# A change to a kernel

A Trainium2 kernel in Tile for eight cores. Each change is traced through the code before it is run; then its result is given, and at the end why.

## The inputs

From the reference program:

~~~python
D_MODEL = 1024
BATCH = 1
SEQ = 256
DEPTH = 2
GRID_W = 64
NA_HEADS = 8
NA_HEAD_DIM = 64
NA_WIDTH = NA_HEADS * NA_HEAD_DIM
NA_KH_MAX = 8
NA_KW = 16
FN_GROUPS = 8
FN_GROUP_DIM = 64
FN_WIDTH = FN_GROUPS * FN_GROUP_DIM
LRU_BLOCKS = 8
LRU_BLOCK_DIM = 64
LRU_WIDTH = LRU_BLOCKS * LRU_BLOCK_DIM
LRU_C = 8.0
CONV_W = 4
CONV_PAD_LEFT = 2
N_BRANCH = 3
BRANCH_WIDTH = 512
SPLITS = [NA_WIDTH, 2 * NA_WIDTH, 3 * NA_WIDTH, 3 * NA_WIDTH + FN_WIDTH,
          3 * NA_WIDTH + FN_WIDTH + LRU_WIDTH, 3 * NA_WIDTH + FN_WIDTH + 2 * LRU_WIDTH]
IN_COLS = 3 * NA_WIDTH + FN_WIDTH + 2 * LRU_WIDTH + N_BRANCH * D_MODEL
D_FF = 3 * D_MODEL
N_EXPERTS = 8
TOP_K = 2
D_FF_EXPERT = D_FF // TOP_K
N_DENSE = (DEPTH + 1) // 2
N_MOE = DEPTH // 2
RMS_EPS = 1e-6
kernel_name = 'hybrid_na_fnet_rglru_moe_encoder'
_drawn_inputs = setup_float32
def setup_float32(seed: int = 0) -> dict:
    key = jax.random.key(0)
    ks = jax.random.split(key, 24)
    f32 = jnp.float32
    def nrm(kk, shape, scale):
        return jax.random.normal(kk, shape, f32) * scale
    a_c = jax.random.uniform(ks[11], (DEPTH, 2, LRU_WIDTH), f32, 0.9, 0.999)
    a_base = a_c ** (1.0 / LRU_C)
    lru_lambda = jnp.log(a_base) - jnp.log1p(-a_base)
    return {
        'x': nrm(ks[0], (BATCH, SEQ, D_MODEL), 1.0),
        'norm_mix_g': 1.0 + nrm(ks[1], (DEPTH, D_MODEL), 0.02),
        'w_in': nrm(ks[2], (DEPTH, D_MODEL, IN_COLS), D_MODEL ** -0.5),
        'b_in': nrm(ks[3], (DEPTH, IN_COLS), 0.02),
        'na_rpb': nrm(ks[4], (DEPTH, NA_HEADS, 2 * NA_KH_MAX - 1, 2 * NA_KW - 1), 0.02),
        'conv_w': nrm(ks[5], (DEPTH, CONV_W, LRU_WIDTH), CONV_W ** -0.5),
        'conv_b': nrm(ks[6], (DEPTH, LRU_WIDTH), 0.02),
        'lru_wa': nrm(ks[7], (DEPTH, 2, LRU_BLOCKS, LRU_BLOCK_DIM, LRU_BLOCK_DIM), LRU_BLOCK_DIM ** -0.5),
        'lru_ba': nrm(ks[8], (DEPTH, 2, LRU_WIDTH), 0.02),
        'lru_wx': nrm(ks[9], (DEPTH, 2, LRU_BLOCKS, LRU_BLOCK_DIM, LRU_BLOCK_DIM), LRU_BLOCK_DIM ** -0.5),
        'lru_bx': nrm(ks[10], (DEPTH, 2, LRU_WIDTH), 0.02),
        'lru_lambda': lru_lambda,
        'w_branch': nrm(ks[12], (DEPTH, N_BRANCH, BRANCH_WIDTH, D_MODEL), BRANCH_WIDTH ** -0.5),
        'w_out': nrm(ks[13], (DEPTH, D_MODEL, D_MODEL), D_MODEL ** -0.5),
        'norm_ffn_g': 1.0 + nrm(ks[14], (DEPTH, D_MODEL), 0.02),
        'ffn_w_gu': nrm(ks[15], (N_DENSE, D_MODEL, 2 * D_FF), D_MODEL ** -0.5),
        'ffn_w_down': nrm(ks[16], (N_DENSE, D_FF, D_MODEL), D_FF ** -0.5),
        'router_w': nrm(ks[17], (N_MOE, D_MODEL, N_EXPERTS), D_MODEL ** -0.5),
        'moe_w_gu': nrm(ks[18], (N_MOE, N_EXPERTS, D_MODEL, 2 * D_FF_EXPERT), D_MODEL ** -0.5),
        'moe_w_down': nrm(ks[19], (N_MOE, N_EXPERTS, D_FF_EXPERT, D_MODEL), D_FF_EXPERT ** -0.5),
        'final_g': 1.0 + nrm(ks[20], (D_MODEL,), 0.02),
    }
def setup_float32(seed=0):
    import zlib
    import numpy as np
    out = dict(_drawn_inputs(seed))
    spreads = {}
    factors = {'na_rpb': 14.599, 'lru_ba': 26.001, 'lru_bx': 7.631, 'final_g': 8.692}
    for name, (base, spread) in spreads.items():
        noise = np.random.default_rng([zlib.crc32(name.encode()), seed]).standard_normal(out[name].shape)
        drawn = base * np.exp(spread * noise) if base else spread * noise
        out[name] = __import__('jax').numpy.asarray(drawn.astype(out[name].dtype))
    for name, factor in factors.items():
        out[name] = (out[name] * factor).astype(out[name].dtype)
    return out
def setup_inputs():
    return {k: jnp.asarray(v).astype(jnp.bfloat16) for k, v in setup_float32(0).items()}
~~~

## The kernel

This version passes the check below. Parts that the changes do not touch are left out, as marked.

~~~python
import contextlib
import numpy as np
import concourse.bass as bass
from concourse import mybir
BF = mybir.dt.bfloat16
F16 = mybir.dt.float16
F32 = mybir.dt.float32
ALU = mybir.AluOpType
AF = mybir.ActivationFunctionType
RG = [list(range(8))]
ALL = ("core_a", "core_b", "hbm")
CAP = 96
def input_shard_spec():
    return {
        "na_rpb": (None, ALL, None, None),
        "conv_w": (None, None, ALL),
        "conv_b": (None, ALL),
        "lru_wa": (None, None, ALL, None, None),
        "lru_wx": (None, None, ALL, None, None),
        "lru_ba": (None, None, ALL),
        "lru_bx": (None, None, ALL),
# ... lines 22 to 28 stand in the diff
def _tables():
    s = np.arange(256)
    d = np.arange(64)
    cs = np.cos(2 * np.pi * np.outer(s, s) / 256) / 16
    ss = -np.sin(2 * np.pi * np.outer(s, s) / 256) / 16
    cd = np.cos(2 * np.pi * np.outer(d, d) / 64) / 8
    sd = np.sin(2 * np.pi * np.outer(d, d) / 64) / 8
    t = {}
    seq = np.stack([cs, ss], 0).reshape(2, 2, 128, 256)
    t["seq"] = seq.transpose(2, 0, 1, 3).reshape(128, 1024).astype(np.float16)
    cds = np.concatenate([cd, sd], 1)
    p = np.arange(128)
    lt = (p[:, None] < p[None, :]).astype(np.float16)
    t["id"] = np.eye(128, dtype=np.float16)
# ... lines 43 to 51 left out
    t["c16"] = np.concatenate([lt, np.concatenate([cds, cds], 0), ii, sumsel.reshape(128, 64), flip], 1).astype(np.float16)
    g = (p[:, None] % 32 == p[None, :] % 32).astype(np.float32)
    t["c32"] = np.concatenate([np.broadcast_to(np.arange(288), (128, 288)), g], 1).astype(np.float32)
# ... lines 55 to 57 left out
    msk = np.where(ok, 0.0, -1e30).astype(np.float32)
    t["mask"] = np.concatenate([msk, msk], 0)
    oh = np.zeros((8, 128, 16), np.float32)
    for r in range(8):
        oh[r, :, r] = 1
        oh[r, :, 8 + r] = 1
    t["oh"] = oh
    return t
def kernel(tc, ins, outs):
    nc = tc.nc
    out = outs[0]
    T = _tables()
    dr = {k: nc.inline_tensor(v, name="tbl_" + k) for k, v in T.items()}
    pid = nc.partition_id()
    with contextlib.ExitStack() as es:
# ... lines 73 to 79 stand in the diff
            return ap.tile(shape, dt, name=name, tag=tag or name, bufs=bufs)
        def PS(shape=(128, 512), dt=F32):
            return pp.tile(list(shape), dt, name="bank", tag="bank")
        sy, sc, ve, po, pe = nc.sync, nc.scalar, nc.vector, nc.gpsimd, nc.tensor
        def after(dma, inst):
# ... lines 85 to 94 stand in the diff
        wg = [W([128, 8, 3, 128], BF, f"wg{l}") for l in range(2)]
        wb, wo = {}, {}
# ... lines 97 to 148 stand in the diff
        bgr = W([128, 2, 3], BF, "bgr")
        for l in range(2):
# ... lines 151 to 171 stand in the diff
        ve.memset(ones32[:], 1.0)
        half = W([128, 2], F32, "half")
        ve.memset(half[:], -0.5)
        identb = W([128, 128], BF, "identb")
        ve.tensor_copy(identb[:], ident[:])
        gnf = W([128, 8], F32, "gnf")
        ve.tensor_copy(gnf[:], gn[:, 0, :])
        uxp = S([128, 259], F16, "uxp")
        def bcast(*jobs):
            with tc.collective(replica_groups=RG, shared_outs=[j[0] for j in jobs], sems=len(jobs)) as cc:
                incs = []
                for i, (dst, src, pattern, sizes, form) in enumerate(jobs):
                    incs.append(cc.remote_dma_broadcast_einops(dst, src, remote_sem=cc.sems[i], sizes=sizes, **{form: pattern}))
                for i, j in enumerate(jobs):
                    cc.wait_inc(cc.sems[i], incs[i], acquire=[j[0]])
        def r_cols(ssum):
            ms = S([128, 2], F32, "ms")
            ve.tensor_scalar(ms[:], ssum, 1.0 / 1024, 1e-6, ALU.mult, ALU.add)
            rc = S([128, 2], F32, "rc")
            po.tensor_tensor(rc[:], ms[:], half[:], ALU.pow)
            return ms, rc
        def r_row(ms, rc, want_rms):
            dr_ = S([128, 2, 128], F32, "dr")
            for h in range(2):
                ve.tensor_scalar(dr_[:, h, :], ident[:], rc[:, h:h + 1], None, ALU.mult)
            pr = PS()
            pe.matmul(pr[:, 0:256], ones32[:], dr_[:].rearrange("p a b -> p (a b)"), start=True, stop=True)
            r = S([128, 256], F32, "r")
            sc.activation(r[:], pr[:, 0:256], AF.Copy)
            if not want_rms:
                return r, None
            rm_ = S([128, 2], F32, "rmsc")
            ve.tensor_tensor(rm_[:], ms[:], rc[:], ALU.mult)
            dm = S([128, 2, 128], F16, "dm")
            for h in range(2):
                ve.tensor_scalar(dm[:, h, :], ident[:], rm_[:, h:h + 1], None, ALU.mult)
            return r, dm
        def residual(pd, hown, hg, hgs, extra=None):
            x16 = S([128, 256], F16, "x16", bufs=2)
            ve.scalar_tensor_tensor(x16[:], pd, hgs, hg[:], ALU.mult, ALU.add)
            hn = S([128, 256], F32, "hown", bufs=2)
            ve.scalar_tensor_tensor(hn[:], pd, 0.5, hown[:], ALU.mult, ALU.add)
            sq = S([128, 256], BF, "sqo")
            sc.activation(sq[:], hn[:], AF.Square)
            pss = PS()
            for h in range(2):
                pe.matmul(pss[:, h:h + 1], sq[:, h * 128:h * 128 + 128], ones[:, 0:1], start=True, stop=True)
            sso = S([128, 2], F32, "sso")
            ve.tensor_copy(sso[:], pss[:, 0:2])
            xg = S([128, 8, 256], F16, "xg", bufs=2)
# ... lines 222 to 246 stand in the diff
            pc = PS()
            for t in range(4):
# ... lines 249 to 260 stand in the diff
            sc.activation(th[:], tr[:], AF.Tanh, scale=sp4[:, l:l + 1], bias=sp4[:, l:l + 1])
            a2 = S([128, 256], F32, "a2")
            ve.tensor_tensor(a2[:], a[:], a[:], ALU.mult)
# ... lines 264 to 277 stand in the diff
            pS = PS((128, 2, 256))
            for qt in range(2):
                pe.matmul(pS[:, qt, :], qf[0:64, qt * 128:qt * 128 + 128], kg[0:64, :], start=True, stop=True)
            sm = S([128, 2, 256], F32, "sm")
            mx = S([128, 2], F32, "mx")
            for qt in range(2):
                j = 2 - 2 * qt
                ve.tensor_tensor_reduce(sm[:, qt, :], pS[:, qt, :], bias8[:, l, j:j + 4, :].rearrange("p a b -> p (a b)"), 1.0, -3e38, ALU.add, ALU.max, mx[:, qt:qt + 1])
            nm = S([128, 2], F32, "nm")
            ve.tensor_scalar(nm[:], mx[:], -0.125, None, ALU.mult)
            pr_ = S([128, 2, 256], F16, "pr_")
# ... lines 289 to 294 stand in the diff
            po.tensor_scalar(u2[64:128], u2[64:128], 0.044715, 1.0, ALU.mult, ALU.add)
# ... lines 296 to 381 stand in the diff
                s = b * 4 + s4
                for h in range(2):
                    pe.transpose(px[:, s4, h * 128:h * 128 + 128], xt[:, h, s:1024:8], identb[:])
            for s4 in range(4):
                s = b * 4 + s4
                if s4 % 2:
                    sc.activation(xg[:, s, :], px[:, s4, :], AF.Copy, scale=gnf[:, s:s + 1])
                else:
                    ve.tensor_scalar(xg[:, s, :], px[:, s4, :], gnf[:, s:s + 1], None, ALU.mult)
        cwf = W([128, 2, 4], F32, "cwf")
        po.tensor_copy(cwf[:], cw[:])
        cbf = W([128, 2], F32, "cbf")
        po.tensor_copy(cbf[:], cb[:])
        dg = W([128, 2, 4, 128], F16, "dg")
        def make_dg(l, e):
            for t in range(4):
                e.tensor_scalar(dg[0:64, l, t, :], ident[0:64], cwf[0:64, l, t:t + 1], None, ALU.mult)
                e.tensor_scalar(dg[64:128, l, t, :], ident[64:128], cwf[64:128, l, 3 - t:4 - t], None, ALU.mult)
        ve.tensor_copy(wa[0][:, :, 1, :], wa[0][:, :, 0, :])
        make_dg(0, ve)
        po.memset(uxp[:], 0.0)
        bd = W([128, 2, 2, 128], BF, "bd")
        po.memset(bd[:], 0.0)
        for a in range(2):
            po.tensor_copy(bd[a * 64:a * 64 + 64, :, :, a * 64:a * 64 + 64], braw[a * 64:a * 64 + 64])
        lbh = W([128, 3, 2], F32, "lbh")
        po.tensor_scalar(lbh[:], lrp[:], 0.5, None, ALU.mult)
        bgh = W([128, 2, 3], F32, "bgh")
        lf = W([128, 2], F32, "lf")
        po.tensor_copy(lf[:], lrp[:, 0, :])
        neg = W([128, 2], F32, "neg")
        po.tensor_scalar(neg[:], lf[:], -1.0, None, ALU.mult)
# ... lines 414 to 418 left out
        ve.tensor_scalar(den[:], ew[:], 2.0, None, ALU.add)
        ve.reciprocal(den[:], den[:])
# ... lines 421 to 425 left out
        ve.tensor_scalar(poly[:], s2[:], 1.0 / 15, 1.0 / 13, ALU.mult, ALU.add)
        for cc in (11, 9, 7, 5, 3, 1):
            ve.tensor_tensor(poly[:], poly[:], s2[:], ALU.mult)
            ve.tensor_scalar(poly[:], poly[:], 1.0 / cc, None, ALU.add)
# ... lines 430 to 432 left out
        ve.scalar_tensor_tensor(sp4[:], poly[:], 8.0, sp4[:], ALU.mult, ALU.add)
        nsp4 = W([128, 2], F32, "nsp4")
        ve.tensor_scalar(nsp4[:], sp4[:], -1.0, None, ALU.mult)
        brep = W([128, 2, 7, 64], BF, "brep")
        bias8 = W([128, 2, 6, 64], F32, "bias8")
        def prep_layer(l):
            pb = PS()
            for nm, pl in PLACE + [("ux", 1)]:
                pe.matmul(pb[:, pl * 64:pl * 64 + 64], ones[0:1, :], brow[0:1, l, SEG[nm], :], start=True, stop=True)
            sc.activation(brep[:, l].rearrange("p a b -> p (a b)"), pb[:, 0:448], AF.Copy)
            prb = PS((128, 8, 64))
            pe.matmul(prb[:, 0:6, :].rearrange("p a b -> p (a b)"), flip, rb[:, l].rearrange("p a b -> p (a b)"), start=True, stop=True)
            ve.scalar_tensor_tensor(bias8[:, l], prb[:, 0:6, :], 8.0, msk[:].rearrange("p (o c) -> p o c", o=1).to_broadcast([128, 6, 64]), ALU.mult, ALU.add)
        prep_layer(0)
        hown = S([128, 256], F32, "hown", bufs=2)
        px = PS((128, 4, 256), BF)
        for h in range(2):
            pe.transpose(px[:, 0, h * 128:h * 128 + 128], xo[:, h, :], identb[:])
        ve.tensor_copy(hown[:], px[:, 0, :])
        gow = W([128, 2, 2], F32, "gow")
        po.tensor_copy(gow[:], gor[:])
        goh = W([128, 2, 2], F32, "goh")
        po.tensor_scalar(goh[:], gor[:], 0.5, None, ALU.mult)
        po.tensor_scalar(bgh[:], bgr[:], 0.5, None, ALU.mult)
        def make_hg(hown, j, l):
            hg = S([128, 256], F32, "hg")
# ... lines 459 to 534 stand in the diff
        for h in range(2):
            pt = PS((128, 8, 128), F16)
            for s in range(8):
                pe.transpose(pt[:, s, :], xg[:, s, h * 128:h * 128 + 128], ident[:])
            sc.activation(xtok[:, h], pt[:], AF.Copy)
        m8 = S([128, 2, 8], F32, "m8")
        for h in range(2):
            ve.max(m8[:, h, :], lg[:, h, :])
        lo = S([128, 2, 8], F32, "lo")
        ve.tensor_tensor(lo[:], lg[:], oh[:], ALU.mult)
        own = S([128, 2], F32, "own")
        ve.tensor_reduce(own[:], lo[:], axis=mybir.AxisListType.X, op=ALU.add)
        mk = S([128, 2], F16, "mk")
        ve.tensor_tensor(mk[:], own[:], m8[:, :, 1], ALU.is_ge)
        ppos = PS()
        pe.matmul(ppos[:, 0:1], lt, mk[:, 0:1], start=True, stop=True)
        pe.matmul(ppos[:, 1:2], lt, mk[:, 1:2], start=True, stop=False)
        pe.matmul(ppos[:, 1:2], ones[:], mk[:, 0:1], start=False, stop=True)
        pe.matmul(ppos[:, 2:3], ones[:], mk[:, 0:1], start=True, stop=False)
        pe.matmul(ppos[:, 2:3], ones[:], mk[:, 1:2], start=False, stop=True)
# ... lines 555 to 559 left out
        ve.tensor_tensor(rm[:], rc[:], mk[:], ALU.mult)
        d = S([128, 2], F32, "d")
        def combine():
# ... lines 563 to 565 left out
            ve.tensor_tensor(d[:], d[:], rc[:], ALU.mult)
            sc.activation(d[:], d[:], AF.Tanh, scale=0.5)
            ve.tensor_scalar(d[:], d[:], 0.25, 0.25, ALU.mult, ALU.add)
            ve.tensor_tensor(d[:], d[:], mk[:], ALU.mult)
        def gather(c0):
            pg = S([128, 2, CAP], F16, "pg")
            for h in range(2):
                ve.tensor_scalar(pg[:, h, :], iota[:, c0:c0 + CAP], pos[:, h:h + 1], rm[:, h:h + 1], ALU.is_equal, ALU.mult)
            xsel = S([128, 8, CAP], F16, "xsel")
            for b in range(2):
                pxs = PS((128, 4, 128))
                for s4 in range(4):
                    s = 4 * b + s4
                    for h in range(2):
                        pe.matmul(pxs[:, s4, 0:CAP], xtok[:, h, s, :], pg[:, h, :], start=(h == 0), stop=(h == 1))
                if b:
                    sc.activation(xsel[:, 4:8, :], pxs[:, :, 0:CAP], AF.Copy)
# ... lines 583 to 585 left out
        def scatter_matrix(c0):
            pcw = S([128, 2, CAP], F16, "pcw")
            ppc = PS((128, 1024), F16)
            for h in range(2):
                ve.tensor_scalar(pcw[:, h, :], iota[:, c0:c0 + CAP], pos[:, h:h + 1], d[:, h:h + 1], ALU.is_equal, ALU.mult)
                pe.transpose(ppc[0:CAP, h * 128:h * 128 + 128], pcw[:, h, :], ident[:])
# ... lines 592 to 594 left out
        def expert_up(xsel):
            ae = S([128, 12, CAP], F16, "ae")
            for m in range(6):
                pm = PS((128, 4, 128))
                for j in range(4):
                    col = (j // 2) * 1536 + m * 256 + (j % 2) * 128
                    for s in range(8):
                        pe.matmul(pm[:, j, 0:CAP], mgu[:, s, col:col + 128], xsel[:, s, :], start=(s == 0), stop=(s == 7))
                t = S([128, 2, CAP], F16, "te", bufs=2)
                sc.activation(t[:], pm[:, 0:2, 0:CAP], AF.Tanh, scale=0.5)
                g2 = S([128, 2, CAP], F16, "g2", bufs=2)
                ve.scalar_tensor_tensor(g2[:], t[:], 1.0, pm[:, 0:2, 0:CAP], ALU.add, ALU.mult)
                ve.tensor_tensor(ae[:, 2 * m:2 * m + 2, :], g2[:], pm[:, 2:4, 0:CAP], ALU.mult)
            return ae
        def expert_down(ae, pct, e, put):
            ye = S([128, 512], F16, "ye", bufs=2)
            py = PS()
            for i in range(12):
                pe.matmul(py[0:CAP, :], ae[:, i, :], mdn[i][:, e * 512:e * 512 + 512], start=(i == 0), stop=(i == 11))
            sc.activation(ye[0:CAP, 0:256], py[0:CAP, 0:256], AF.Copy)
            ve.tensor_copy(ye[0:CAP, 256:512], py[0:CAP, 256:512])
            for h in range(2):
                pq = PS()
# ... lines 618 to 623 left out
        po.tensor_copy(h16[:], hown[:])
        hres = S([128, 8, 32], F16, "hres")
        bcast((hres[:], h16[:], "R p (S m) -> S p R m", {"m": 32}, "rearrange"))
        ae = expert_up(xsel)
        parts = [S([128, 2, 512], F16, f"part{e}", tag=f"pa{e}") for e in range(2)]
        rcm = S([128, 2, 2, 512], F16, "rcm", tag="rcv")
        def put_copy(e, h, pq):
            if h:
                sc.activation(parts[e][:, h, :], pq[:], AF.Copy)
            else:
                ve.tensor_copy(parts[e][:, h, :], pq[:])
        pz = PS()
        for e in range(2):
            expert_down(ae, pct, e, put_copy)
            bcast((rcm[:, e], parts[e][:], "R (S p) h d -> S (R p) h d", None, "rearrange"))
        for g in range(4):
            for q in range(2):
                pe.matmul(pz[g * 32:g * 32 + 32, q * 128:q * 128 + 128], hres[:, 2 * g + q, :], ident[:], start=(q == 0), stop=False, tile_position=(0, g * 32))
# ... lines 642 to 646 left out
        pn = PS()
        pe.matmul(pn[:, 0:1], grp, zs[:], start=True, stop=True)
        zr = S([128, 1], F32, "zr")
        ve.tensor_scalar(zr[:], pn[:, 0:1], 1.0 / 1024, 1e-6, ALU.mult, ALU.add)
        po.tensor_tensor(zr[:], zr[:], half[:, 0:1], ALU.pow)
        fin = S([128, 256], BF, "fin")
        ve.scalar_tensor_tensor(fin[:], pz[:, 0:256], zr[:], fg[:], ALU.mult, ALU.mult)
        fall = S([128, 8, 256], BF, "fall", tag="mall")
        bcast((fall[:], fin[:], "R p f -> S p R f", None, "repeat"))
        ov = out[0].rearrange("(r m) (g f) -> g m r f", r=8, g=4)
        for g in range(4):
            e = sy if g % 2 else sc
            e.dma_start(out=ov[g], in_=fall[g * 32:g * 32 + 32])
~~~

## The check

Each version is built for the chip and then run in the instruction-level simulator with its race detector on. The run must end, and the outputs must be finite and agree with the reference within bounds. A version can fail by a data race, a semaphore race, a deadlock, NaN or inf, wrong values, a read of memory that it has not written, or a refusal by the build. The simulator fills memory that was never written with NaN and refuses most reads of bytes that still belong to an earlier tile. Tile gives a tile its slot at its first write; tiles of one tag take their slots in the order in which the code first writes them, while other ready work may be reordered; a deadlock over slots is found when the kernel is built.

## Change 1, to the kernel above

~~~diff
--- before.py
+++ after.py
@@ -22,7 +22,7 @@
         "lru_lambda": (None, None, ALL),
         "w_branch": (None, None, None, ALL),
         "w_out": (None, None, ALL),
-        "ffn_w_down": (None, ALL, None),
+        "ffn_w_down": (None, None, ALL),
         "moe_w_gu": (None, ALL, None, None),
         "moe_w_down": (None, ALL, None, None),
     }
@@ -73,7 +73,8 @@
         es.enter_context(nc.allow_non_contiguous_dma(reason="small parameter loads"))
         wp = es.enter_context(tc.sbuf_pool(name="wp", bufs=1))
         ap = es.enter_context(tc.sbuf_pool(name="ap", bufs=1))
-        pp = es.enter_context(tc.psum_pool(name="pp", bufs=8))
+        pp = es.enter_context(tc.psum_pool(name="pp", bufs=7))
+        pw = es.enter_context(tc.psum_pool(name="pw", bufs=1))
         def W(shape, dt, name, tag=None):
             return wp.tile(shape, dt, name=name, tag=tag or name)
         def S(shape, dt, name, bufs=1, tag=None):
@@ -85,10 +86,10 @@
             tc.add_manual_dep(dma.ins, inst.ins.name,
                               mybir.DependencyInfo(mybir.DependencyClass.Sync, mybir.DependencyReason.DATA))
         ident = W([128, 128], F16, "ident")
+        xt = S([128, 2, 1024], BF, "xt", tag="rcv")
+        for h in range(2):
+            sy.dma_start(out=xt[:, h], in_=ins["x"][0, h * 128:h * 128 + 128, :])
         sc.dma_start(out=ident[:], in_=dr["id"][:, :])
-        xt = S([128, 2, 1024], BF, "xt", tag="rcv")
-        for h in range(2):
-            sy.dma_start(out=xt[:, h], in_=ins["x"][0, h * 128:h * 128 + 128, :])
         gn = W([128, 2, 8], BF, "gn")
         sc.dma_start(out=gn[:], in_=ins["norm_mix_g"].rearrange("l (p s) -> p l s", s=8))
         wa = [W([128, 8, 7, 64], BF, f"wa{l}") for l in range(2)]
@@ -97,52 +98,54 @@
         SEG = {"q": 0, "k": 1, "v": 2, "uf": 3, "ux": 4, "ug": 5}
         PLACE = [("ux", 0), ("q", 2), ("uf", 3), ("k", 4), ("ug", 5), ("v", 6)]
         win = [ins["w_in"][l].rearrange("(p s) c -> p s c", s=8) for l in range(2)]
-        def load_wa(l, names):
-            return [sy.dma_start(out=wa[l][:, :, pl, :], in_=win[l][:, :, bass.ds(pid * 64 + SEG[nm] * 512, 64)])
-                    for nm, pl in PLACE if nm in names]
-        def load_wg(l):
-            return [sy.dma_start(out=wg[l][:, :, k, :], in_=win[l][:, :, bass.ds(pid * 128 + 3072 + k * 1024, 128)])
-                    for k in range(3)]
-        def load_mix(l):
+        def load_wa(l, nm):
+            pl = dict(PLACE)[nm]
+            return sy.dma_start(out=wa[l][:, :, pl, :], in_=win[l][:, :, bass.ds(pid * 64 + SEG[nm] * 512, 64)])
+        def load_wg(l, k):
+            return sy.dma_start(out=wg[l][:, :, k, :], in_=win[l][:, :, bass.ds(pid * 128 + 3072 + k * 1024, 128)])
+        def load_wb(l):
             wb[l] = W([128, 3, 4, 128], BF, f"wb{l}", tag="wb")
+            return sy.dma_start(out=wb[l][:], in_=ins["w_branch"][l].rearrange("k (p s) c -> p k s c", s=4))
+        def load_wo(l):
             wo[l] = W([128, 8, 128], BF, f"wo{l}", tag="wo")
-            return [sy.dma_start(out=wb[l][:], in_=ins["w_branch"][l].rearrange("k (p s) c -> p k s c", s=4)),
-                    sy.dma_start(out=wo[l][:], in_=ins["w_out"][l].rearrange("(p s) c -> p s c", s=8))]
-        load_wa(0, ("ux",))
-        brow = W([1, 2, 6, 64], BF, "brow")
-        for l in range(2):
-            sc.dma_start(out=brow[:, l], in_=ins["b_in"][l:l + 1, 0:3072].rearrange("o (g r) -> o g r", g=6)[:, :, bass.ds(pid * 64, 64)])
+            return sy.dma_start(out=wo[l][:], in_=ins["w_out"][l].rearrange("(p s) c -> p s c", s=8))
         cw = W([128, 2, 4], BF, "cw")
         cb = W([128, 2], BF, "cb")
         for h in range(2):
-            sc.dma_start(out=cw[h * 64:h * 64 + 64], in_=ins["conv_w"].rearrange("l t d -> d l t"))
-            sc.dma_start(out=cb[h * 64:h * 64 + 64], in_=ins["conv_b"].rearrange("l d -> d l"))
-        load_wa(0, ("q", "uf"))
+            po.dma_start(out=cw[h * 64:h * 64 + 64], in_=ins["conv_w"].rearrange("l t d -> d l t"))
         braw = W([128, 2, 2, 64], BF, "braw")
         for j, nm in enumerate(("lru_wa", "lru_wx")):
-            sc.dma_start(out=braw[:, j], in_=ins[nm].rearrange("l a o c d -> (a o c) l d"))
+            po.dma_start(out=braw[:, j], in_=ins[nm].rearrange("l a o c d -> (a o c) l d"))
         lrp = W([128, 3, 2], BF, "lrp")
         for j, nm in enumerate(("lru_lambda", "lru_ba", "lru_bx")):
-            sc.dma_start(out=lrp[:, j, :], in_=ins[nm].rearrange("l a d -> (a d) l"))
-        load_wa(0, ("k", "ug", "v"))
+            po.dma_start(out=lrp[:, j, :], in_=ins[nm].rearrange("l a d -> (a d) l"))
+        for h in range(2):
+            po.dma_start(out=cb[h * 64:h * 64 + 64], in_=ins["conv_b"].rearrange("l d -> d l"))
+        brow = W([1, 2, 6, 64], BF, "brow")
+        load_wa(0, "ux")
+        sy.dma_start(out=brow[:, 0], in_=ins["b_in"][0:1, 0:3072].rearrange("o (g r) -> o g r", g=6)[:, :, bass.ds(pid * 64, 64)])
+        for nm in ("q", "uf", "k", "ug", "v"):
+            load_wa(0, nm)
         c16 = W([128, 576], F16, "c16")
-        sc.dma_start(out=c16[:], in_=dr["c16"][:, :])
+        sy.dma_start(out=c16[:], in_=dr["c16"][:, :])
         lt, cds, ii, sumsel, flip = (c16[:, 0:128], c16[:, 128:256], c16[:, 256:384].rearrange("p (h m) -> p h m", h=2),
                                      c16[:, 384:448].rearrange("p (h m) -> p h m", h=2), c16[:, 448:576])
         msk = W([128, 64], F32, "msk")
-        sc.dma_start(out=msk[:], in_=dr["mask"][:, :])
+        sy.dma_start(out=msk[:], in_=dr["mask"][:, :])
         rb = W([128, 2, 6, 64], BF, "rb")
         rpt = ins["na_rpb"][0, 0, :, :].tensor
-        for l in range(2):
-            for h in range(2):
-                src = bass.AP(rpt, l * 465 + (5 - h) * 31 - 48, [[1, 64], [31, 6], [1, 64]])
-                sc.dma_start(out=rb[h * 64:h * 64 + 64, l], in_=src)
+        def load_rb(l):
+            return [sy.dma_start(out=rb[h * 64:h * 64 + 64, l], in_=bass.AP(rpt, l * 465 + (5 - h) * 31 - 48, [[1, 64], [31, 6], [1, 64]]))
+                    for h in range(2)]
+        load_rb(0)
+        for k in range(3):
+            load_wg(0, k)
+        seq = W([128, 2, 2, 256], F16, "seq")
+        sy.dma_start(out=seq[:].rearrange("p a b c -> p (a b c)"), in_=dr["seq"][:, :])
+        load_wb(0)
         xo = W([128, 2, 128], BF, "xo")
         sy.dma_start(out=xo[:], in_=ins["x"][0].rearrange("(h p) d -> p h d", p=128)[:, :, bass.ds(pid * 128, 128)])
-        load_wg(0)
-        seq = W([128, 2, 2, 256], F16, "seq")
-        sy.dma_start(out=seq[:].rearrange("p a b c -> p (a b c)"), in_=dr["seq"][:, :])
-        load_mix(0)
+        load_wo(0)
         gor = W([128, 2, 2], BF, "gor")
         for j, nm in enumerate(("norm_ffn_g", "norm_mix_g")):
             sy.dma_start(out=gor[:, j, :], in_=ins[nm].rearrange("l (k q) -> q l k", q=128)[:, :, bass.ds(pid, 1)].rearrange("q l k -> q (l k)"))
@@ -151,21 +154,46 @@
             sy.dma_start(out=bgr[:, l, :], in_=ins["b_in"][l, bass.ds(pid * 128 + 3072, 2176)].rearrange("(k q) -> q k", q=128)[:, 0:17:8])
         fgu = W([128, 8, 2, 384], BF, "fgu")
         v = ins["ffn_w_gu"][0].rearrange("(p s) c -> p s c", s=8)
-        for j in range(2):
-            for hf in range(2):
+        for hf in range(2):
+            for j in range(2):
                 sy.dma_start(out=fgu[:, 4 * hf:4 * hf + 4, j, :], in_=v[:, 4 * hf:4 * hf + 4, bass.ds(pid * 384 + j * 3072, 384)])
-        fdn = W([128, 3, 1024], BF, "fdn")
-        for i in range(3):
-            sy.dma_start(out=fdn[:, i], in_=ins["ffn_w_down"][0, i * 128:i * 128 + 128, :])
+        fdn = W([128, 8, 3, 128], BF, "fdn")
+        sy.dma_start(out=fdn[:, 0:4], in_=ins["ffn_w_down"][0].rearrange("(r p i) c -> p r i c", r=8, i=3)[:, 0:4])
+        sy.dma_start(out=fdn[:, 4:8], in_=ins["ffn_w_down"][0].rearrange("(r p i) c -> p r i c", r=8, i=3)[:, 4:8])
         mgu = W([128, 8, 3072], BF, "mgu")
         mgv = ins["moe_w_gu"][0, 0].rearrange("(p s) c -> p s c", s=8)
-        def load_mgu(m, q):
-            res = []
-            for b in (0, 1536):
-                o = b + m * 256
-                res.append(sy.dma_start(out=mgu[:, q * 4:q * 4 + 4, o:o + 256], in_=mgv[:, q * 4:q * 4 + 4, o:o + 256]))
-            return res
         mdv = ins["moe_w_down"][0, 0].rearrange("(i p) c -> p i c", p=128)
+        c32 = W([128, 416], F32, "c32")
+        iota, grp = c32[:, 0:288], c32[:, 288:416]
+        oh = W([128, 2, 8], F32, "oh")
+        rw = W([128, 8, 8], BF, "rw")
+        fg = W([128, 256], BF, "fg")
+        def mgu_load(m, q, b):
+            o = b * 1536 + m * 256
+            return lambda: sy.dma_start(out=mgu[:, q * 4:q * 4 + 4, o:o + 256], in_=mgv[:, q * 4:q * 4 + 4, o:o + 256])
+        late = [lambda nm=nm: load_wa(1, nm) for nm in ("ux", "q", "uf", "k", "ug", "v")]
+        late += [lambda: sy.dma_start(out=brow[:, 1], in_=ins["b_in"][1:2, 0:3072].rearrange("o (g r) -> o g r", g=6)[:, :, bass.ds(pid * 64, 64)])]
+        late += [lambda h=h: sy.dma_start(out=rb[h * 64:h * 64 + 64, 1], in_=bass.AP(rpt, 465 + (5 - h) * 31 - 48, [[1, 64], [31, 6], [1, 64]])) for h in range(2)]
+        late += [lambda k=k: load_wg(1, k) for k in range(3)]
+        late += [lambda: load_wb(1), lambda: load_wo(1)]
+        late += [mgu_load(m, q, b) for m in range(6) for q in range(2) for b in range(2)]
+        late += [lambda: sy.dma_start(out=c32[:], in_=dr["c32"][:, :]),
+                 lambda: sy.dma_start(out=oh[:].rearrange("p a b -> p (a b)"), in_=dr["oh"][bass.ds(pid, 1)].rearrange("o p e -> (o p) e")),
+                 lambda: sy.dma_start(out=rw[:], in_=ins["router_w"][0].rearrange("(p s) e -> p s e", s=8))]
+        late += [lambda g=g: sy.dma_start(out=fg[g * 32:g * 32 + 32, :], in_=ins["final_g"][g * 256:g * 256 + 256].rearrange("(o c) -> o c", o=1).to_broadcast([32, 256])) for g in range(4)]
+        mdn = []
+        def mdn_load(i):
+            def go():
+                if i == 0:
+                    t = [W([128, 6, 1024], BF, "mdna", tag="fgu"), W([128, 3, 1024], BF, "mdnb", tag="fdn"), W([128, 3, 1024], BF, "mdnc", tag="wg0")]
+                    mdn.extend([t[0][:, i] for i in range(6)] + [t[1][:, i] for i in range(3)] + [t[2][:, i] for i in range(3)])
+                return sy.dma_start(out=mdn[i], in_=mdv[:, i, :])
+            return go
+        late += [mdn_load(i) for i in range(12)]
+        def release(n, inst):
+            for _ in range(n):
+                if late:
+                    after(late.pop(0)(), inst)
         ones = W([128, 128], BF, "ones")
         ve.memset(ones[:], 1.0)
         ones32 = W([128, 128], F32, "ones32")
@@ -222,25 +250,31 @@
             ssa = S([128, 8, 2], F32, "ssa")
             bcast((xg[:], x16[:], "R (d s) f -> S (R d) s f", {"s": 8}, "repeat"),
                   (ssa[:], sso[:], "R p f -> S p R f", None, "repeat"))
+            fill(x16[:], 16)
             ssum = S([128, 2], F32, "ssum")
             ve.tensor_reduce(ssum[:], ssa[:].rearrange("p r h -> p h r"), axis=mybir.AxisListType.X, op=ALU.add)
             return xg, ssum, hn
-        def mixer(l, xg, ssum, hown, hg, hgs):
+        scrap = pw.tile([128, 512], F32, name="scrap")
+        def fill(src, n, w=256):
+            for _ in range(n):
+                pe.matmul(scrap[:, 0:w], ident[0:src.shape[0], :], src, start=True, stop=True)
+        def mixer(l, xg, ssum, hown, hg, hgs, n1, n2, n3):
             w = wa[l]
             ms, rc = r_cols(ssum)
+            firsts = []
             def proj(c0):
                 ps = PS()
                 for s in range(8):
                     lh = w[:, s, c0:c0 + 2, :].rearrange("p a b -> p (a b)")
-                    pe.matmul(ps[:, 0:256], lh, xg[:, s, :], start=(s == 0), stop=False)
+                    firsts.append(pe.matmul(ps[:, 0:256], lh, xg[:, s, :], start=(s == 0), stop=False))
                 return ps
             def close(ps, c0):
                 lh = brep[:, l, c0:c0 + 2, :].rearrange("p a b -> p (a b)")
                 for h in range(2):
                     pe.matmul(ps[:, h * 128:h * 128 + 128], lh, dm[:, h, :], start=False, stop=(h == 1))
+            r, dm = r_row(ms, rc, True)
             p3 = proj(0)
-            p1 = proj(2)
-            r, dm = r_row(ms, rc, True)
+            release(n1, firsts[0])
             close(p3, 0)
             ve.tensor_tensor(uxp[0:64, 2:258], p3[0:64, 0:256], r[0:64], ALU.mult)
             ve.tensor_tensor(uxp[64:128, 256:0:-1], p3[64:128, 0:256], r[64:128], ALU.mult)
@@ -249,12 +283,11 @@
                 pe.matmul(pc[:, 0:256], dg[:, l, t, :], uxp[:, t:t + 256], start=(t == 0), stop=(t == 3))
             c = S([128, 256], F16, "c")
             ve.tensor_scalar(c[:], pc[:, 0:256], cbf[:, l:l + 1], None, ALU.add)
-            pr = PS()
-            pe.matmul(pr[:, 0:256], bd[:, 0, l, :], c[:], start=True, stop=True)
-            pi = PS()
-            pe.matmul(pi[:, 0:256], bd[:, 1, l, :], c[:], start=True, stop=True)
+            pr = PS((128, 2, 256))
+            for j in range(2):
+                pe.matmul(pr[:, j, :], bd[:, j, l, :], c[:], start=True, stop=True)
             tr = S([128, 256], F32, "tr")
-            sc.activation(tr[:], pr[:, 0:256], AF.Tanh, scale=0.5, bias=lbh[:, 1, l:l + 1])
+            sc.activation(tr[:], pr[:, 0, :], AF.Tanh, scale=0.5, bias=lbh[:, 1, l:l + 1])
             a = S([128, 256], F32, "a")
             sc.activation(a[:], tr[:], AF.Exp, scale=nsp4[:, l:l + 1], bias=nsp4[:, l:l + 1])
             th = S([128, 256], F32, "th")
@@ -264,14 +297,11 @@
             om = S([128, 256], F32, "om")
             ve.scalar_tensor_tensor(om[:], a2[:], 1.0, th[:], ALU.add, ALU.mult)
             ve.memset(om[:, 0:1], 1.0)
-            ti = S([128, 256], F32, "ti")
-            sc.activation(ti[:], pi[:, 0:256], AF.Tanh, scale=0.5, bias=lbh[:, 2, l:l + 1])
-            ic = S([128, 256], F32, "ic")
-            ve.scalar_tensor_tensor(ic[:], ti[:], 1.0, c[:], ALU.add, ALU.mult)
-            p2 = proj(4)
+            p1 = proj(2)
             close(p1, 2)
             qf = S([128, 256], F16, "qf")
             ve.tensor_tensor(qf[:], p1[:, 0:256], r[:], ALU.mult)
+            p2 = proj(4)
             close(p2, 4)
             kg = S([128, 256], F16, "kg")
             ve.tensor_tensor(kg[:], p2[:, 0:256], r[:], ALU.mult)
@@ -289,6 +319,51 @@
             sums = S([128, 2], F32, "sums")
             for qt in range(2):
                 sc.activation(pr_[:, qt, :], sm[:, qt, :], AF.Exp, scale=0.125, bias=nm[:, qt:qt + 1], accum_out=sums[:, qt:qt + 1])
+            ti = S([128, 256], F32, "ti")
+            sc.activation(ti[:], pr[:, 1, :], AF.Tanh, scale=0.5, bias=lbh[:, 2, l:l + 1])
+            ic = S([128, 256], F32, "ic")
+            ve.scalar_tensor_tensor(ic[:], ti[:], 1.0, c[:], ALU.add, ALU.mult)
+            mul = S([128, 256], F32, "mul")
+            sc.activation(mul[:], om[:], AF.Sqrt, scale=0.25)
+            bt = S([128, 256], F32, "bt")
+            ve.tensor_tensor(bt[:], mul[:], ic[:], ALU.mult)
+            hs = S([128, 256], F16, "hs")
+            ve.tensor_tensor_scan(hs[:], a[:], bt[:], 0.0, ALU.mult, ALU.add)
+            ve.reciprocal(sums[:], sums[:])
+            p16 = S([128, 2, 256], F16, "p16")
+            for qt in range(2):
+                ve.tensor_scalar(p16[:, qt, :], pr_[:, qt, :], sums[:, qt:qt + 1], None, ALU.mult)
+            pv = PS((128, 2, 256))
+            for h in range(2):
+                for s in range(8):
+                    pe.matmul(pv[:, h, 0:64], xg[:, s, h * 128:h * 128 + 128], w[:, s, 6, :], start=(s == 0), stop=False)
+                pe.matmul(pv[:, h, 0:64], dm[:, h, :], brep[:, l, 6, :], start=False, stop=True)
+            vt = S([128, 2, 64], F16, "vt")
+            for h in range(2):
+                sc.activation(vt[:, h, :], pv[:, h, 0:64], AF.Copy, scale=rc[:, h:h + 1])
+            pT = PS((128, 2, 256), F16)
+            for qt in range(2):
+                for kt in range(2):
+                    pe.transpose(pT[:, kt, qt * 128:qt * 128 + 128], p16[:, qt, kt * 128:kt * 128 + 128], ident[:])
+            pTs = S([128, 2, 256], F16, "pTs")
+            ve.tensor_copy(pTs[:], pT[:])
+            yab = S([64, 2, 256], F16, "yab")
+            py = PS()
+            for kt in range(2):
+                pe.matmul(py[0:64, 0:256], vt[:, kt, :], pTs[:, kt, :], start=(kt == 0), stop=(kt == 1))
+            ve.tensor_copy(yab[:, 0, :], py[0:64, 0:256])
+            pA = PS((128, 2, 256))
+            for h in range(2):
+                pe.matmul(pA[:, h, 0:128], qf[64:128, h * 128:h * 128 + 128], cds[64:128, :], start=True, stop=True)
+            fa = S([128, 2, 128], F16, "fa")
+            sc.activation(fa[:], pA[:, :, 0:128], AF.Copy)
+            pB = PS()
+            n = 0
+            for h in range(2):
+                for j in range(2):
+                    pe.matmul(pB[0:64, 0:256], fa[:, h, j * 64:j * 64 + 64], seq[:, j, h, :], start=(n == 0), stop=(n == 3))
+                    n += 1
+            sc.activation(yab[:, 1, :], pB[0:64, 0:256], AF.Copy)
             u = kg[64:128, :]
             u2 = S([128, 256], F32, "u2")
             po.tensor_tensor(u2[64:128], u, u, ALU.mult)
@@ -296,86 +371,52 @@
             po.tensor_tensor(u2[64:128], u2[64:128], u, ALU.mult)
             tg = S([128, 256], F32, "tg")
             sc.activation(tg[64:128], u2[64:128], AF.Tanh, scale=0.7978845608028654)
-            mul = S([128, 256], F32, "mul")
-            sc.activation(mul[:], om[:], AF.Sqrt, scale=0.25)
-            bt = S([128, 256], F32, "bt")
-            ve.tensor_tensor(bt[:], mul[:], ic[:], ALU.mult)
-            hs = S([128, 256], F16, "hs")
-            ve.tensor_tensor_scan(hs[:], a[:], bt[:], 0.0, ALU.mult, ALU.add)
+            gl = S([128, 256], F32, "gl")
+            ve.scalar_tensor_tensor(gl[64:128], tg[64:128], 1.0, u, ALU.add, ALU.mult)
+            gs = S([128, 3, 256], F32, "gs")
+            for k in range(3):
+                pg = PS()
+                for s in range(8):
+                    pe.matmul(pg[:, 0:256], wg[l][:, s, k, :], xg[:, s, :], start=(s == 0), stop=(s == 7))
+                ve.tensor_tensor(gs[:, k, :], pg[:, 0:256], r[:], ALU.mult)
             pH = PS()
             pe.matmul(pH[64:128, 0:256], ii[:, 0, :], hs[:], start=True, stop=False)
             pe.matmul(pH[64:128, 0:256], ii[:, 1, :], hs[:, ::-1], start=False, stop=True)
-            gl = S([128, 256], F32, "gl")
-            ve.scalar_tensor_tensor(gl[64:128], tg[64:128], 1.0, u, ALU.add, ALU.mult)
             yc = S([128, 256], F16, "yc")
             ve.tensor_tensor(yc[64:128], pH[64:128, 0:256], gl[64:128], ALU.mult)
-            pv = PS((128, 2, 256))
-            for h in range(2):
-                for s in range(8):
-                    pe.matmul(pv[:, h, 0:64], xg[:, s, h * 128:h * 128 + 128], w[:, s, 6, :], start=(s == 0), stop=False)
-                pe.matmul(pv[:, h, 0:64], dm[:, h, :], brep[:, l, 6, :], start=False, stop=True)
-            vt = S([128, 2, 64], F16, "vt")
-            for h in range(2):
-                sc.activation(vt[:, h, :], pv[:, h, 0:64], AF.Copy, scale=rc[:, h:h + 1])
-            pA = PS((128, 2, 256))
-            for h in range(2):
-                pe.matmul(pA[:, h, 0:128], qf[64:128, h * 128:h * 128 + 128], cds[64:128, :], start=True, stop=True)
-            fa = S([128, 2, 128], F16, "fa")
-            sc.activation(fa[:], pA[:, :, 0:128], AF.Copy)
-            pB = PS()
-            n = 0
-            for h in range(2):
-                for j in range(2):
-                    pe.matmul(pB[0:64, 0:256], fa[:, h, j * 64:j * 64 + 64], seq[:, j, h, :], start=(n == 0), stop=(n == 3))
-                    n += 1
-            yab = S([64, 2, 256], F16, "yab")
-            sc.activation(yab[:, 1, :], pB[0:64, 0:256], AF.Copy)
-            ve.reciprocal(sums[:], sums[:])
-            p16 = S([128, 2, 256], F16, "p16")
-            for qt in range(2):
-                ve.tensor_scalar(p16[:, qt, :], pr_[:, qt, :], sums[:, qt:qt + 1], None, ALU.mult)
-            pT = PS((128, 2, 256), F16)
-            for qt in range(2):
-                for kt in range(2):
-                    pe.transpose(pT[:, kt, qt * 128:qt * 128 + 128], p16[:, qt, kt * 128:kt * 128 + 128], ident[:])
-            pTs = S([128, 2, 256], F16, "pTs")
-            ve.tensor_copy(pTs[:], pT[:])
-            py = PS()
-            for kt in range(2):
-                pe.matmul(py[0:64, 0:256], vt[:, kt, :], pTs[:, kt, :], start=(kt == 0), stop=(kt == 1))
-            ve.tensor_copy(yab[:, 0, :], py[0:64, 0:256])
             yAB = S([128, 4, 2, 256], F16, "yAB")
             yC = S([128, 4, 256], F16, "yC")
             bcast((yAB[:], yab[:], "R (d s) b f -> S (R d) s b f", {"s": 4}, "repeat"),
                   (yC[:], yc[64:128], "R (d s) f -> S (R d) s f", {"s": 4}, "repeat"))
             gt = S([128, 3, 256], F16, "gt")
             for k in range(3):
-                pg = PS()
-                for s in range(8):
-                    pe.matmul(pg[:, 0:256], wg[l][:, s, k, :], xg[:, s, :], start=(s == 0), stop=(s == 7))
-                gs = S([128, 256], F32, "gs", bufs=2)
-                ve.tensor_tensor(gs[:], pg[:, 0:256], r[:], ALU.mult)
-                sc.activation(gt[:, k, :], gs[:], AF.Tanh, scale=0.5, bias=bgh[:, l, k:k + 1])
+                sc.activation(gt[:, k, :], gs[:, k, :], AF.Tanh, scale=0.5, bias=bgh[:, l, k:k + 1])
+            fill(yab[:, 0, :], 16)
             m = S([128, 3, 256], F16, "m")
             for k in range(3):
                 pk = PS()
                 for s in range(4):
                     rhs = yC[:, s, :] if k == 2 else yAB[:, s, k, :]
-                    pe.matmul(pk[:, 0:256], wb[l][:, k, s, :], rhs, start=(s == 0), stop=(s == 3))
+                    im = pe.matmul(pk[:, 0:256], wb[l][:, k, s, :], rhs, start=(s == 0), stop=(s == 3))
                 ve.scalar_tensor_tensor(m[:, k, :], gt[:, k, :], 1.0, pk[:, 0:256], ALU.add, ALU.mult)
                 if k:
                     ve.tensor_tensor(m[:, 0, :], m[:, 0, :], m[:, k, :], ALU.add)
+            release(n2, im)
             mall = S([128, 8, 256], F16, "mall")
             bcast((mall[:], m[:, 0, :], "R (d s) f -> S (R d) s f", {"s": 8}, "repeat"))
+            fill(m[:, 0, :], 16)
             pd = PS()
             for s in range(8):
-                pe.matmul(pd[:, 0:256], wo[l][:, s, :], mall[:, s, :], start=(s == 0), stop=(s == 7))
+                im = pe.matmul(pd[:, 0:256], wo[l][:, s, :], mall[:, s, :], start=(s == 0), stop=(s == 7))
+            release(n3, im)
             return residual(pd[:, 0:256], hown, hg, hgs)
         ssum = S([128, 2], F32, "ssum")
         sqj = S([128, 1024], BF, "sqj", tag="part")
         for h in range(2):
             sc.activation(sqj[:], xt[:, h, :], AF.Square, accum_out=ssum[:, h:h + 1])
         xg = S([128, 8, 256], F16, "xg", bufs=2)
+        for _ in range(24):
+            pe.matmul(scrap[:, 0:128], ones[:], ones[:], start=True, stop=True)
         for b in range(2):
             px = PS((128, 4, 256), BF)
             for s4 in range(4):
@@ -459,76 +500,49 @@
             po.tensor_scalar(hg[:], hown[:], gow[:, j, l:l + 1], None, ALU.mult)
             return hg, goh[:, j, l:l + 1]
         hg, hgs = make_hg(hown, 0, 0)
-        xg, ssum, hown = mixer(0, xg, ssum[:], hown, hg, hgs)
+        xg, ssum, hown = mixer(0, xg, ssum[:], hown, hg, hgs, 0, 2, 2)
         ms, rc = r_cols(ssum[:])
-        act = S([128, 3, 256], F16, "act")
-        r = None
+        r, _ = r_row(ms, rc, False)
+        acts = []
+        jobs = []
         for i in range(3):
             pgu = PS((128, 2, 256))
             for j in range(2):
                 for s in range(8):
-                    first = pe.matmul(pgu[:, j, :], fgu[:, s, j, i * 128:i * 128 + 128], xg[:, s, :], start=(s == 0), stop=(s == 7))
+                    im = pe.matmul(pgu[:, j, :], fgu[:, s, j, i:384:3], xg[:, s, :], start=(s == 0), stop=(s == 7))
                     if i == 0 and j == 0 and s == 0:
-                        g_ffn = first
-            if r is None:
-                r, _ = r_row(ms, rc, False)
+                        release(10, im)
             gu = S([128, 2, 256], F16, "gu", bufs=2)
             ve.tensor_tensor(gu[:], pgu[:], r[:].rearrange("p (o c) -> p o c", o=1).to_broadcast([128, 2, 256]), ALU.mult)
             tg = S([128, 256], F16, "tgf", bufs=2)
             sc.activation(tg[:], gu[:, 0, :], AF.Tanh, scale=0.5)
             gg = S([128, 256], F16, "gg", bufs=2)
             ve.scalar_tensor_tensor(gg[:], tg[:], 1.0, gu[:, 0, :], ALU.add, ALU.mult)
-            ve.tensor_tensor(act[:, i, :], gg[:], gu[:, 1, :], ALU.mult)
-        for d_ in load_wa(1, ("ux", "q", "uf", "k", "ug", "v")) + load_wg(1) + load_mix(1):
-            after(d_, g_ffn)
+            act = S([128, 256], F16, f"act{i}")
+            ve.tensor_tensor(act[:], gg[:], gu[:, 1, :], ALU.mult)
+            aall = S([128, 8, 256], F16, f"aall{i}", tag=("part", "rcv", "mall")[i])
+            acts.append(aall)
+            jobs.append((aall[:], act[:], "R p f -> S p R f", None, "repeat"))
+        bcast(*jobs)
+        fill(act[:], 16)
         hg, hgs = make_hg(hown, 1, 1)
         make_dg(1, po)
+        prep_layer(1)
         po.tensor_copy(wa[1][:, :, 1, :], wa[1][:, :, 0, :])
-        prep_layer(1)
-        part = S([128, 8, 256], F16, "part")
-        for j2 in range(4):
-            pdn = PS((128, 2, 256))
-            for jj in range(2):
-                j = 2 * j2 + jj
-                for i in range(3):
-                    pe.matmul(pdn[:, jj, :], fdn[:, i, j * 128:j * 128 + 128], act[:, i, :], start=(i == 0), stop=(i == 2))
-            if j2 % 2:
-                sc.activation(part[:, 2 * j2:2 * j2 + 2, :], pdn[:], AF.Copy)
-            else:
-                ve.tensor_copy(part[:, 2 * j2:2 * j2 + 2, :], pdn[:])
-        rcv = S([128, 8, 256], F16, "rcv")
-        bcast((rcv[:], part[:], "R p S f -> S p R f", None, "rearrange"))
         pd = PS()
-        for s in range(8):
-            pe.matmul(pd[:, 0:256], ident[:], rcv[:, s, :], start=(s == 0), stop=(s == 7))
+        for i in range(3):
+            for s in range(8):
+                im = pe.matmul(pd[:, 0:256], fdn[:, s, i, :], acts[i][:, s, :], start=(i == 0 and s == 0), stop=(i == 2 and s == 7))
+        release(2, im)
         xg, ssum, hown = residual(pd[:, 0:256], hown, hg, hgs)
-        for m in range(6):
-            for q in range(2):
-                for d_ in load_mgu(m, q):
-                    after(d_, g_ffn)
-        mdn = [W([128, 6, 1024], BF, "mdna", tag="fgu"), W([128, 3, 1024], BF, "mdnb", tag="fdn"), W([128, 3, 1024], BF, "mdnc", tag="wg0")]
-        mdn = [mdn[0][:, i] for i in range(6)] + [mdn[1][:, i] for i in range(3)] + [mdn[2][:, i] for i in range(3)]
-        for i in range(12):
-            after(sy.dma_start(out=mdn[i], in_=mdv[:, i, :]), g_ffn)
-        c32 = W([128, 416], F32, "c32")
-        iota, grp = c32[:, 0:288], c32[:, 288:416]
-        oh = W([128, 2, 8], F32, "oh")
-        rw = W([128, 8, 8], BF, "rw")
-        fg = W([128, 256], BF, "fg")
-        dl = [sc.dma_start(out=c32[:], in_=dr["c32"][:, :]),
-              sc.dma_start(out=oh[:].rearrange("p a b -> p (a b)"), in_=dr["oh"][bass.ds(pid, 1)].rearrange("o p e -> (o p) e")),
-              sc.dma_start(out=rw[:], in_=ins["router_w"][0].rearrange("(p s) e -> p s e", s=8))]
-        for g in range(4):
-            dl.append(sc.dma_start(out=fg[g * 32:g * 32 + 32, :], in_=ins["final_g"][g * 256:g * 256 + 256].rearrange("(o c) -> o c", o=1).to_broadcast([32, 256])))
-        for d_ in dl:
-            after(d_, g_ffn)
         hg, hgs = make_hg(hown, 0, 1)
-        xg, ssum, hown = mixer(1, xg, ssum[:], hown, hg, hgs)
+        xg, ssum, hown = mixer(1, xg, ssum[:], hown, hg, hgs, 14, 2, 2)
         ms, rc = r_cols(ssum[:])
         pl = PS((128, 2, 256))
         for h in range(2):
             for s in range(8):
-                pe.matmul(pl[:, h, 0:8], xg[:, s, h * 128:h * 128 + 128], rw[:, s, :], start=(s == 0), stop=(s == 7))
+                im = pe.matmul(pl[:, h, 0:8], xg[:, s, h * 128:h * 128 + 128], rw[:, s, :], start=(s == 0), stop=(s == 7))
+        release(99, im)
         lg = S([128, 2, 8], F32, "lg")
         ve.tensor_copy(lg[:], pl[:, :, 0:8])
         xtok = S([128, 2, 8, 128], F16, "xtok", tag="yAB")
~~~

### Trace

1. The diff, hunk by hunk.
   - Shard spec: `ffn_w_down` is split on columns instead of rows.
   - Pools: `pp` goes from 8 to 7 banks, and `pw` takes 1.
   - Loads: `xt` is issued before `ident`; several small loads move to the gpsimd queue; the loaders now take one item each.
   - `fdn` becomes [128, 8, 3, 128].
   - `late` and `release` are new, and they defer layer 1 weights, `mgu`, `c32`, `oh`, `rw`, `fg` and `mdn`.
   - `residual` gains a `fill`; `scrap` and `fill` are new.
   - `mixer` gets n1, n2, n3 and is reordered; `pr` joins `pi` in one bank; `gs` becomes [128, 3, 256].
   - The FFN now gathers `act` into three `aall` tiles on tags part, rcv and mall, then contracts against `fdn`.
   - The router block gains `release(99, im)`.

2. FFN sharding. `fgu[:, s, j, i:384:3]` gives 128 columns: for i=0 they are 0, 3, ..., 381; for i=2 they are 2, 5, ..., 383. Partition q of `act{i}` is hidden unit pid*384 + 3q + i. `fdn` uses "(r p i) c -> p r i c" with r=8, i=3, so `fdn[q, r, i]` is row 384r + 3q + i. `aall` is "R p f -> S p R f", so slot s holds rank s. The product `fdn[:, s, i, :]` with `acts[i][:, s, :]` matches for s=0, 4 and 7. The output is 128 own columns, the shape `residual` takes. The 24 matmuls open at i=0, s=0 and close at i=2, s=7. The values agree.

3. Tags of the FFN. `aall0` takes part after `sqj` (2048 B against 4096 B, sized to the maximum). `aall1` takes rcv after `xt`, whose last reader is the transposes before mixer 0. `aall2` takes mall after mixer 0's `mall`, last read by the `wo[0]` matmuls. `rcm` and mixer 1's `mall` come after the FFN matmuls that read those slots. No holder outlives its need.

4. PSUM. 7 + 1 = 8 banks. `scrap` is 2 KiB, is written only by the tensor engine, and nothing reads it, so no second engine meets its bank. In the mixer, `p3` is closed and read before `pc`; `p1` is read before `p2` is opened. Can a held bank block a later one? The most held together is about two or three (`pr` is still read by the `ti` activation after `p1`, `p2` and `pS`), below 7. That closes.

5. `pr` in one bank: two matmuls at `pr[:, 0, :]` and `pr[:, 1, :]`, each start and stop. The second's start clears bits of the bank, not data, and neither group continues afterwards. The PSUM page of the Trainium skill says `first_mm` clears bits only, so `pr[:, 0, :]` keeps its value.

6. `fill` operands. `fill(x16[:], 16)` uses `ident[0:128]`, K=128, N=256, both F16. `fill(yab[:, 0, :], 16)` uses `ident[0:64]` with a 64-partition source, K=64 on both sides. `fill(act[:], 16)` is full width. The warm-up multiplies `ones` by `ones` at N=128, after their memset. All are legal and all sources are written earlier.

7. The contents of `late`, in order. Six `wa[1]` loads: positions 1 to 6. `brow[:, 1]`: 7. `rb` for layer 1: 8, 9. `wg[1]`: 10 to 12. `wb`, `wo`: 13, 14. The `mgu` loads are 6*2*2 = 24: positions 15 to 38. `c32` is 39, `oh` 40, `rw` 41, `fg` 42 to 45, `mdn` 46 to 57.

8. The pops, in program order. `mixer(0, ..., 0, 2, 2)` pops 4. `release(10, im)` in the FFN at i=0, j=0, s=0 brings 14. So `wa[1]`, `brow`, `rb`, `wg[1]`, `wb[1]` and `wo[1]` are loaded before `prep_layer(1)`, before the copy of `wa[1][:, :, 0, :]` and before mixer 1. That part is in order. `release(2, im)` after the down matmuls brings 16. `mixer(1, ..., 14, 2, 2)` adds 18 and brings 34.

9. Is `rw` written before the router reads it? After mixer 1 the count is 34, so positions 35 to 57 remain: four `mgu` loads, then `c32`, `oh`, `rw`. The router then runs `im = pe.matmul(pl[:, h, 0:8], xg[...], rw[:, s, :], ...)` for h=0, s=0 through h=1, s=7. Only after these 16 matmuls comes `release(99, im)`, whose seventh pop is the `sy.dma_start(out=rw[:], ...)`. No other printed line writes `rw`; the old `dl` list that loaded it before mixer 1 is removed. So every read of `rw` stands before its only write.

10. Could the scheduler place the load first? The dependencies follow the written order: the read stands first, so the later DMA becomes a write after read. `after(late.pop(0)(), inst)` adds a synchronising edge between that DMA and `im`, the last router matmul, whichever schedule is taken. The load therefore cannot come ahead of the reads. The tile also has no slot yet, since a slot is given at the first write. The tag `rw` is its own, so no earlier tile supplied bytes.

11. Remaining places. `mdn` reuses fgu (12288 B), fdn (6144 B) and wg0 (6144 B) with equal sizes, and their readers end before the router. `mdn[i]` is filled when position 46 + i is popped in `release(99)`, before `expert_down`. `iota`, `oh`, `grp` and `fg` are first read after `release(99)`. `mgu` is read in `expert_up`, later still. Only `rw` is on the wrong side.

12. Weighing. Steps 2 to 6 leave no fault. Step 9 is certain on every schedule: the first router matmul reads a weight tile that no instruction has written. It should be met as a read of never-written memory, either refused when the unwritten tile is referenced or seen as NaN from fresh SBUF. A cycle over the missing slot, met in the build, is the less likely form. The forecast is a failure by an unwritten read.

Verdict before the run: it reads memory that it has not written, or goes out of bounds (chance of passing: 3 in 100).

### Result

The version read memory that it had not written, or went out of bounds.

~~~text
concourse.bass_interp.WorkerFailure: Worker process crashed during simulation: 1 (exit code 1), 2 (exit code 1), 3 (exit code 1), 4 (exit code 1), 5 (exit code 1), 8 (exit code 1)
Worker 1 raised RuntimeError: Attempt to read data for sbuf tensor rw_180 (id: 32) accessed memory that's uninitialized
(The other workers' errors are in this exception's `raised`, and on stderr.)
~~~

## Trying a fix

Step 9 found this fault: worker 1's uninitialised sbuf tensor `rw_180` (id 32) is `rw`, entry 41, read when only 34 entries are popped. The repair makes it entry 15, popped by `release(2, im)` after the FFN down matmuls, and leaves `release(99, im)` alone.

~~~diff
--- before.py
+++ after.py
@@ -177,8 +177,8 @@
         late += [lambda k=k: load_wg(1, k) for k in range(3)]
         late += [lambda: load_wb(1), lambda: load_wo(1)]
+        late += [lambda: sy.dma_start(out=rw[:], in_=ins["router_w"][0].rearrange("(p s) e -> p s e", s=8))]
         late += [mgu_load(m, q, b) for m in range(6) for q in range(2) for b in range(2)]
         late += [lambda: sy.dma_start(out=c32[:], in_=dr["c32"][:, :]),
-                 lambda: sy.dma_start(out=oh[:].rearrange("p a b -> p (a b)"), in_=dr["oh"][bass.ds(pid, 1)].rearrange("o p e -> (o p) e")),
-                 lambda: sy.dma_start(out=rw[:], in_=ins["router_w"][0].rearrange("(p s) e -> p s e", s=8))]
+                 lambda: sy.dma_start(out=oh[:].rearrange("p a b -> p (a b)"), in_=dr["oh"][bass.ds(pid, 1)].rearrange("o p e -> (o p) e"))]
         late += [lambda g=g: sy.dma_start(out=fg[g * 32:g * 32 + 32, :], in_=ins["final_g"][g * 256:g * 256 + 256].rearrange("(o c) -> o c", o=1).to_broadcast([32, 256])) for g in range(4)]
         mdn = []
~~~

The first 14 entries keep their places, so layer 1 still has its weights in time. `rw` is entry 15 and is written before mixer 1, so the router's reads wait for it. The `mgu` entries move back by one and `c32` and `oh` keep positions 40 and 41 or nearby, all first read after `release(99, im)`. The total stays 57 and no space is added. What remains is a fault beyond the router that the crash hid, which the printed code does not show. Chance of passing: 88 in 100.

The patched version passed the check.

The run confirms the move of `rw` to entry 15; the patched version was not run on a chip. It cures the fault and adds no order beyond the queue's own. One fewer `mgu` load is popped before the router, 19 against 20. In the forecast's "keep positions 40 and 41 or nearby" only "keep" is wrong: `c32` and `oh` move from 39 and 40 to 40 and 41. No other printed tile needs mending.

## Why change 1 failed

The deciding rule comes from the code: `release` takes loads strictly from the front of `late` and ties each behind the instruction it is given. The older kernel issued the `rw` load in `dl`, before mixer 1, so the router's reads waited for it. A chip would be harmed too (not run): the weights arrive after the router has used whatever SBUF held.

The trace in hindsight. Step 9 decided it, on the recount in steps 7 and 8. Step 10 rightly used the `after` edge to exclude a rescue by reordering. Step 12 left open whether the build would meet a missing slot first; the result settles that it did not, since the simulator ran and refused the read. The places cleared in steps 2 to 6 are borne out in the simulator by the patched version, which keeps them.

To carry over. When loads move into a queue drained in counted batches, number the entries and sum the pops ahead of each tile's first reader. A load tied behind the very instruction that reads its tile can never serve that read.
